# A change to a kernel

A Trainium2 kernel in raw Bass. Each change is traced through the code before it is run; then its result is given, and at the end why.

## The inputs

From the reference program:

~~~python
D_MODEL = 1024
BATCH = 1
SEQ = 512
DEPTH = 1
N_META = 16
BLOCK = 128
N_PAD = BLOCK - N_META
HG_HEADS = 4
HG_DK = 128
HG_DV = 128
HG_WIDTH = HG_HEADS * HG_DK
AT_QHEADS = 8
AT_KVHEADS = 2
AT_GROUP = AT_QHEADS // AT_KVHEADS
AT_HDIM = 64
AT_WIDTH = AT_QHEADS * AT_HDIM
AT_KV_WIDTH = AT_KVHEADS * AT_HDIM
WINDOW = 128
IN_COLS = 4 * HG_WIDTH + AT_WIDTH + 2 * AT_KV_WIDTH + 2 * D_MODEL
PK_HEADS = 8
N_KEYS = 128
N_EXPERTS = N_KEYS * N_KEYS
D_QUERY = 256
D_HALF = D_QUERY // 2
TOPK = 16
TOK_BLOCK = 256
EPS = 1e-6
kernel_name = "hybrid_hgrn2_swa_sink_peer_block"
_drawn_inputs = setup_inputs
def setup_inputs(seed: int = 0) -> dict:
    key = jax.random.key(seed)
    ks = jax.random.split(key, 17)
    f32 = jnp.float32
    nrm = lambda k, shape, s: jax.random.normal(k, shape, f32) * s
    return {
        "x": nrm(ks[0], (BATCH, SEQ, D_MODEL), 1.0),
        "meta_tokens": nrm(ks[1], (N_META, D_MODEL), 1.0),
        "mix_norm_g": 1.0 + nrm(ks[2], (DEPTH, D_MODEL), 0.02),
        "w_in": nrm(ks[3], (DEPTH, D_MODEL, IN_COLS), D_MODEL ** -0.5),
        "b_gate": nrm(ks[4], (DEPTH, 2 * D_MODEL), 0.02),
        "hg_lb_logits": nrm(ks[5], (DEPTH + 1, HG_WIDTH), 0.1),
        "hg_norm_g": 1.0 + nrm(ks[6], (DEPTH, HG_HEADS * HG_DV), 0.02),
        "attn_sinks": nrm(ks[7], (DEPTH, AT_QHEADS), 0.5),
        "w_branch_hg": nrm(ks[8], (DEPTH, HG_HEADS * HG_DV, D_MODEL), (HG_HEADS * HG_DV) ** -0.5),
        "w_branch_attn": nrm(ks[9], (DEPTH, AT_WIDTH, D_MODEL), AT_WIDTH ** -0.5),
        "w_out": nrm(ks[10], (DEPTH, D_MODEL, D_MODEL), D_MODEL ** -0.5),
        "ffn_norm_g": 1.0 + nrm(ks[11], (DEPTH, D_MODEL), 0.02),
        "peer_w_q": nrm(ks[12], (DEPTH, D_MODEL, PK_HEADS * D_QUERY), D_MODEL ** -0.5),
        "peer_subkeys": nrm(ks[13], (DEPTH, PK_HEADS, 2, N_KEYS, D_HALF), D_HALF ** -0.5),
        "peer_u": nrm(ks[14], (DEPTH, N_EXPERTS, D_MODEL), D_MODEL ** -0.5),
        "peer_v": nrm(ks[15], (DEPTH, N_EXPERTS, D_MODEL), 0.5),
        "final_norm_g": 1.0 + nrm(ks[16], (D_MODEL,), 0.02),
    }
def setup_inputs(seed=0):
    import zlib
    import numpy as np
    out = dict(_drawn_inputs(seed))
    spreads = {}
    factors = {'b_gate': 4.14, 'hg_norm_g': 2.715, 'attn_sinks': 61.629, 'final_norm_g': 8.19}
    for name, (base, spread) in spreads.items():
        noise = np.random.default_rng([zlib.crc32(name.encode()), seed]).standard_normal(out[name].shape)
        drawn = base * np.exp(spread * noise) if base else spread * noise
        out[name] = __import__('jax').numpy.asarray(drawn.astype(out[name].dtype))
    for name, factor in factors.items():
        out[name] = (out[name] * factor).astype(out[name].dtype)
    return out
~~~

## The kernel

This version passes the check below. Parts that the changes do not touch are left out, as marked.

~~~python
from contextlib import ExitStack
import concourse.bass as bass
from concourse import mybir
F32 = mybir.dt.float32
F32R = mybir.dt.float32r
U32 = mybir.dt.uint32
ALU = mybir.AluOpType
ACT = mybir.ActivationFunctionType
AX_X = mybir.AxisListType.X
P = 128
D = 1024
DC = D // P
TOK = 512
TT = TOK // P
META = 16
LEN = META + TOK
EPS = 1e-6
HH = 4
CH = 32
# ... lines 20 to 23 left out
AQ = 8
# ... lines 25 to 28 left out
RH = 8
RS = 2 * RH
NK = 128
TOP = 16
PAIRS = [TOP // (a + 1) for a in range(TOP)]
STARTS = [sum(PAIRS[:a]) for a in range(TOP)]
# ... lines 35 to 46 left out
DENSE = TOK - P
DTILES = TT - 1
GRP = 4
NGRP = NK // GRP
GT = 32
# ... lines 52 to 63 stand in the diff
GATES_HG = 6
GATES_MID = 16
GATES_AT = 8
assert NCH * GATES_HG + 2 * GATES_MID + TT * AQ * GATES_AT == N_GATE * 3 * DC
SPLIT = (("hi", "hi"), ("hi", "lo"), ("lo", "hi"))
def need(eng, semaphore, value):
    if not (isinstance(value, int) and value <= 0):
        eng.wait_ge(semaphore, value)
def gates_before(n):
    return NCH * GATES_HG + GATES_MID + min(n, TT * AQ) * GATES_AT + (GATES_MID if n > TT * AQ else 0)
# ... lines 74 to 80 stand in the diff
        self.eng, self.sem, self.count = eng, sem, 0
    def mark(self, ins):
        ins.then_inc(self.sem, 1)
        self.count += 1
        return self.count
    def done(self, ins):
        self.eng.wait_ge(self.sem, self.mark(ins))
    def until(self, count):
        self.eng.wait_ge(self.sem, count)
def build(nc, xT, x, params, sinks, ffn_g, final_g, wstream, uT, u, v, gates_dram, out):
    ctx = ExitStack()
    with ctx:
        BASE = 16512
        def at(name, shape, dt, offset):
            return nc.alloc_sbuf_tensor_at(name, shape, dt, offset=BASE + offset)
        def sem(name):
            return ctx.enter_context(nc.semaphore(name))
        C, A, B, Z, G0, RING, E, X = 0, 8192, 41984, 58880, 105344, 138112, 162688, 179584
        ident = at("ident", [P, P], F32, C)
        ones = at("ones", [P, P], F32, C + 512)
        iota = at("iota", [P, P], F32, C + 1024)
# ... lines 102 to 155 left out
        hT = {k: at("hT" + k, [P, DC, TOK], F32R, G0 + i * 16384) for i, k in enumerate(("hi", "lo"))}
        keys = {k: at("keys" + k, [P, RS, NK], F32R, E + 16384 + i * 8192) for i, k in enumerate(("hi", "lo"))}
        q2 = {k: at("q2" + k, [P, 2, TOK], F32R, A + i * 4096) for i, k in enumerate(("hi", "lo"))}
        score = at("score", [P, 2, TT, NK], F32, A + 8192)
        scut = at("scut", [P, 2, TT, NK], F32, A + 12288)
        top_v = at("top_v", [P, TT, RS, TOP], F32, A + 16384)
        top_i = at("top_i", [P, TT, RS, TOP], U32, A + 20480)
        top_f = at("top_f", [P, TT, RS, TOP], F32, A + 24576)
# ... lines 164 to 180 stand in the diff
        uraw = at("uraw", [P, 2, D], F32, RING)
        uw = {k: at("uw" + k, [P, 2, D], F32R, RING + 8192 + i * 8192) for i, k in enumerate(("hi", "lo"))}
        act0 = at("act0", [P, 18, DENSE], F32, 60416)
        act1 = at("act1", [P, 18, DENSE], F32, A)
        act2 = [at("act2", [P, DENSE], F32, 58880), at("act3", [P, DENSE], F32, E + 12288)]
        vraw = at("vraw", [P, 2, D], F32, E + 4096)
        vw = {k: at("vw" + k, [P, 2, D], F32R, 35840 + i * 8192) for i, k in enumerate(("hi", "lo"))}
        act_w = {k: at("aw" + k, [P, 2, DENSE], F32R, 52224 + i * 3072) for i, k in enumerate(("hi", "lo"))}
# ... lines 189 to 193 left out
        fin_sq = at("fin_sq", [P, D], F32, G0 + 20480)
        def stored_act(n):
            s = n % LAG
            return act0[:, s] if s < 18 else act1[:, s - 18] if s < 36 else act2[s - 36][:]
        ps = ctx.enter_context(nc.psum_tensor("ps", [P, 8, 512], F32))
        vec, poo = sem("vec"), sem("poo")
        names = """par_in acc_in fin_in consts xsq_ok xsum_ok sd_ok rstd_ok z_copied gate_copied zn_out yhi_ok y_ok w_hi w_lo w_used z_out
# ... lines 201 to 207 stand in the diff
        w_in, g_store, u_in, v_in, gm_in = ([sem(f"{n}{k}") for k in range(2)] for n in ("w_in", "g_store", "u_in", "v_in", "gm_in"))
# ... lines 209 to 214 stand in the diff
        def _(sp):
            sp.dma_start(par[:], params).then_inc(S["par_in"], 16)
            sp.dma_start(sink[:], sinks.to_broadcast([P, AQ])).then_inc(S["par_in"], 16)
            sp.dma_start(raw[:, 0, :], wstream[0]).then_inc(w_in[0], 16)
            for c in range(DC):
                sp.dma_start(xt[:, c, :], xT[:, c, :]).then_inc(xt_in[c], 16)
                if c == 1:
                    sp.dma_start(raw[:, c, :], wstream[c]).then_inc(w_in[c], 16)
            with sp.Fori(1, N_TILES // 2, 1) as it:
                for k in range(2):
                    sp.wait_ge(S["w_lo"], it * 2 + (k - 1))
                    sp.dma_start(raw[:, k, :], wstream[bass.ds(it * 2 + k, 1)].rearrange("o p d -> p (o d)")
                                 ).then_inc(w_in[k], 16)
            def load_u(n, block=None):
                sp.dma_start(uraw[:, n % 2, :], uT[n] if block is None else block).then_inc(u_in[n % 2], 16)
            for k in range(2):
                sp.wait_ge(S["w_lo"], N_TILES - 1 + k)
                load_u(k)
            with sp.Fori(1, U_TOP // 2 + 1, 1) as it:
                for k in range(2):
                    sp.wait_ge(S["u_lo"], it * 2 + (k - 1))
                    load_u(k, uT[bass.ds(it * 2 + k, 1)].rearrange("o p d -> p (o d)"))
            def next_u(n):
                sp.wait_ge(S["u_lo"], n - 1)
                load_u(n)
            def next_v(m):
                need(sp, S["v_lo"], m - 1)
                sp.dma_start(vraw[:, m % 2, :], v[m * P:(m + 1) * P]).then_inc(v_in[m % 2], 16)
# ... lines 243 to 267 stand in the diff
                    next_u(LAG + m + 4)
                if m + 4 < NK:
                    next_v(m + 4)
                if (m + 2) % GRP == GRP - 1 and (m + 2) // GRP + 2 < NGRP:
                    next_gates((m + 2) // GRP + 2)
                if m == NPAIR + 2:
                    sp.wait_ge(S["u_mm"], NK)
                    sp.dma_start(fin_g[:], final_g.to_broadcast([P, D])).then_inc(S["fin_in"], 16)
            for tt in range(TT):
                sp.wait_ge(S["fin_ok"], tt + 1)
                sp.dma_start(out[tt * P:(tt + 1) * P, :], fin_o[:, tt, :]).then_inc(S["stored"], 16)
            sp.wait_ge(S["stored"], 16 * TT)
        @block.gpsimd
        def _(pool):
# ... lines 282 to 300 left out
            def split_lo(n, k, dst):
                pool.wait_ge(S["w_hi"], n + 1)
                pool.tensor_tensor(dst["lo"], raw[:, k, :], dst["hi"].bitcast(F32), ALU.subtract).then_inc(S["w_lo"], 1)
# ... lines 304 to 307 left out
            def scale_blocks(first, last, dst, shift, copied, ok):
                with pool.Fori(first // 2, last // 2, 1) as it:
                    for k in range(2):
                        own = dst[:, bass.ds(it * 2 + (k - shift), 1)]
                        split_lo(it * 2 + (k + 2), k, slot(k))
                        pool.wait_ge(S[copied], it * 2 + (k + 1 - (T_GATE if dst is gates else 0)))
                        pool.tensor_tensor(own, own, rstd[:].unsqueeze(1), ALU.mult).then_inc(S[ok], 1)
# ... lines 315 to 328 left out
            def u_split(n):
                pool.wait_ge(S["u_hi"], n + 1)
                pool.tensor_tensor(uw["lo"][:, n % 2, :], uraw[:, n % 2, :], uw["hi"][:, n % 2, :].bitcast(F32),
                                   ALU.subtract).then_inc(S["u_lo"], 1)
            for n in range(U_TOP + 1):
                if n == 4:
                    pool.wait_ge(S["topf_ok"], 1)
                    pool.tensor_copy(step_f[:, :, :, 0:1], top_f[:, :, :, 0:1])
# ... lines 337 to 350 stand in the diff
            if n == 4:
                return avnat[:].rearrange("p t c -> p (t c)")
            return knat[:, n - 5, :] if n < 9 else kmeta[:]
        def transposed_src(n):
            dst = transposed_dst(n)
# ... lines 356 to 359 left out
        def _(act):
            def split_hi(n, k, dst=None):
# ... lines 362 to 366 left out
                act.activation(w["hi"][:, k, :] if dst is None else dst, raw[:, k, :], ACT.Copy).then_inc(S["w_hi"], 1)
            act.wait_ge(S["par_in"], 32)
            split_hi(0, 0)
            for c in range(DC):
                act.wait_ge(xt_in[c], 16)
                act.activation(y["hi"][:, c, :], xt[:, c, :], ACT.Copy, scale=mix_g[:, c:c + 1]).then_inc(S["yhi_ok"], 1)
# ... lines 373 to 376 left out
            act.activation(sd[:], ps[:, 4, :], ACT.Sqrt, bias=eps[:], scale=1.0 / D).then_inc(S["sd_ok"], 1)
# ... lines 378 to 380 left out
            act.activation(lbw[:, 3:5], lbw[:, 1:3], ACT.Exp).then_inc(S["lb_exp"], 1)
            def z_tiles(first, last, dst, shift, meta):
                with act.Fori(first // 2, last // 2, 1) as it:
                    for k in range(2):
                        own = bass.ds(it * 2 + (k - shift), 1)
                        act.wait_ge(S["w_used"], it * 2 + (k + 1))
                        if meta:
                            act.activation(znat[:, own, :], ps[0:META, 2 + k:3 + k, 0:P],
                                           ACT.Copy, scale=meta_sd[:, 1:2]).then_inc(S["zn_out"], 1)
# ... lines 390 to 392 left out
            def gate_out(t):
                act.wait_ge(S["w_used"], T_GATE + t + 1)
                act.activation(gates[:, t, :], ps[:, 2 + t % 2, :], ACT.Copy).then_inc(S["gate_copied"], 1)
# ... lines 396 to 428 left out
            def exponentials(n):
                s, lo = n % 2, P if n < AQ else 0
# ... lines 431 to 434 left out
            def turned(n):
                s, lo = n % 2, P if n < AQ else 0
# ... lines 437 to 468 left out
            act.dma_start(ffn_row[:], ffn_g.to_broadcast([P, D])).then_inc(S["ffn_in"], 16)
            act.dma_start(acc[:], x.rearrange("(t p) d -> p t d", p=P)).then_inc(S["acc_in"], 16)
            for c in range(DC):
# ... lines 472 to 475 left out
                act.activation(m["hi"][:, c, :], mtmp[:, c % 2, 0, :], ACT.Copy).then_inc(S["m_hi"], 1)
# ... lines 477 to 480 left out
            for tt in range(TT + 1):
                if tt < TT:
# ... lines 483 to 487 left out
                    act.activation(rowstat[:, 1, tt:tt + 1], rowstat[:, 0, tt:tt + 1], ACT.Sqrt, bias=eps[:],
                                   scale=1.0 / D).then_inc(S["ysd_ok"], 1)
# ... lines 490 to 495 left out
            def u_split(n, k):
                act.wait_ge(u_in[k], (n - k) * 8 + 16)
                need(act, S["u_mm"], n - 1)
                act.activation(uw["hi"][:, k, :], uraw[:, k, :], ACT.Copy).then_inc(S["u_hi"], 1)
            for n in range(RS + 1):
# ... lines 501 to 504 left out
                if n < RS:
                    act.wait_ge(S["w_used"], T_KEYS + n + 1)
                    need(act, S["s_mm"], n - 1)
                    act.activation(q2["hi"][:, n % 2, :], ps[:, n % 2, :], ACT.Copy).then_inc(S["q_hi"], 1)
                    if T_WQ + n + 2 < N_TILES:
                        split_hi(T_WQ + n + 2, n % 2)
                if n >= 1:
                    act.wait_ge(S["s_mm"], n)
                    need(act, S["s_used"], n - 2)
                    act.activation(score[:, (n - 1) % 2], ps[:, 2 + (n - 1) % 2, :].rearrange("p (t n) -> p t n", t=TT),
# ... lines 515 to 528 stand in the diff
            def squares(tt):
                act.activation(fin_sq[:], acc[:, tt, :], ACT.Square, accum_out=rowstat[:, 0, tt:tt + 1]).then_inc(S["fss_ok"], 1)
            def spread(tt):
                act.wait_ge(S["fss_ok"], tt + 1)
                act.activation(rowstat[:, 1, tt:tt + 1], rowstat[:, 0, tt:tt + 1], ACT.Sqrt, bias=eps[:],
                               scale=1.0 / D).then_inc(S["fsd_ok"], 1)
            def v_split(m):
                act.wait_ge(v_in[m % 2], m // 2 * 16 + 16)
                need(act, S["v_mm"], m - 1)
                act.activation(vw["hi"][:, m % 2, :], vraw[:, m % 2, :], ACT.Copy).then_inc(S["v_hi"], 1)
            def weight_hi(m):
                act.wait_ge(S["prod_ok"], m + 1)
                need(act, S["v_mm"], m - 1)
                act.activation(act_w["hi"][:, m % 2, :], prod[:, m % 2, :], ACT.Copy).then_inc(S["aw_hi"], 1)
            for n in range(U_TOP):
                if n == 2:
                    act.wait_ge(S["tops_ok"], RS)
# ... lines 546 to 570 stand in the diff
                u_split(n + 2, n % 2)
                gelu(n)
            for k in range(2):
                act.wait_ge(g_store[k], 16 * NPIECE // 2)
            weight_hi(0)
            weight_hi(1)
            summed = [next(vb for vb in range(NK) if items_before(vb + 1) >= DOTS * (c + 1)) for c in range(P // DOTS)]
            for vb in range(NK):
# ... lines 579 to 591 left out
                if vb == FIN_AT:
                    act.wait_ge(S["item_ok"], ITEMS)
                    act.wait_ge(S["u_mm"], NK)
# ... lines 595 to 601 left out
        def _(dve):
            chain = Chain(dve, vec)
            dve.wait_ge(S["w_hi"], 1)
            dve.tensor_tensor(w["lo"][:, 0, :], raw[:, 0, :], w["hi"][:, 0, :].bitcast(F32),
                              ALU.subtract).then_inc(S["w_lo"], 1)
# ... lines 607 to 609 left out
                dve.scalar_tensor_tensor(out=y["lo"][:, c, :], in0=xt[:, c, :], scalar=mix_g[:, c:c + 1],
                                         in1=y["hi"][:, c, :].bitcast(F32), op0=ALU.mult, op1=ALU.subtract
                                         ).then_inc(S["y_ok"], 1)
# ... lines 613 to 664 left out
            for c in range(NCH):
                if c * CH % P == 0:
# ... lines 667 to 669 left out
                    for r in range(P // CH):
                        own = slice(r * CH, (r + 1) * CH)
# ... lines 672 to 693 left out
            def logits(n):
                s, lo = n % 2, P if n < AQ else 0
# ... lines 696 to 704 left out
            def normalise(n):
                s, lo = n % 2, P if n < AQ else 0
# ... lines 707 to 710 left out
            def attention_lo(tt):
                own = slice(tt * P, (tt + 1) * P)
                dve.wait_ge(S["oat_hi"], tt + 1)
                dve.tensor_tensor(oat["lo"][:, :, own], ps[:, tt % 2, :].rearrange("p (c t) -> p c t", c=4),
                                  oat["hi"][:, :, own].bitcast(F32), ALU.subtract).then_inc(S["oat_ok"], 1)
            dve.wait_ge(S["consts"], 1)
            for n in range(TT * AQ + 1):
# ... lines 718 to 721 left out
                if 1 <= n <= HH * TT:
                    h, own = (n - 1) // TT, slice((n - 1) % TT * P, ((n - 1) % TT + 1) * P)
# ... lines 724 to 729 left out
                    dve.tensor_tensor(ohg["lo"][:, h, :], o_hg[:, h, :], ohg["hi"][:, h, :].bitcast(F32),
                                      ALU.subtract).then_inc(S["ohg_ok"], 1)
# ... lines 732 to 744 left out
                dve.tensor_tensor(m["lo"][:, c, :], mtmp[:, s, 0, :], m["hi"][:, c, :].bitcast(F32),
                                  ALU.subtract).then_inc(S["m_ok"], 1)
            dve.wait_ge(S["acc_in"], 16)
            dve.wait_ge(S["ffn_in"], 16)
            for tt in range(TT + 2):
                for n in (2 * tt, 2 * tt + 1) if tt < TT else ():
# ... lines 751 to 754 left out
                    own = acc[:, n // 2, n % 2 * 512:(n % 2 + 1) * 512]
# ... lines 756 to 761 left out
                for n in (2 * tt - 4, 2 * tt - 3) if tt >= 2 else ():
                    dve.wait_ge(S["ht_hi"], n + 1)
                    dve.tensor_tensor(turned_hT("lo", n), ps[:, n, :].rearrange("p (c t) -> p c t", c=4),
                                      turned_hT("hi", n).bitcast(F32), ALU.subtract).then_inc(S["ht_ok"], 1)
            def set_tops(n):
# ... lines 767 to 775 left out
                ins.then_inc(S["s_used"], 1)
                dve.wait_ge(S["s_used"], n + 1)
# ... lines 778 to 782 left out
                ins.then_inc(S["tops_ok"], 1)
            for n in range(RS + 1):
                if n < RS:
                    dve.wait_ge(S["q_hi"], n + 1)
                    dve.tensor_tensor(q2["lo"][:, n % 2, :], ps[:, n % 2, :], q2["hi"][:, n % 2, :].bitcast(F32),
                                      ALU.subtract).then_inc(S["q_ok"], 1)
# ... lines 789 to 800 left out
            bests = best[:].rearrange("p t h k -> p (t h) k")
# ... lines 802 to 804 left out
            for n in range(TT * RH):
                dve.max_index(pos_u[:, n, 0:8], bests[:, n, 0:8], cand[:, n, :])
            for n in range(TT * RH):
                ins = dve.match_replace(ccut[:, n, :], bests[:, n, 0:8], cand[:, n, :], LOWEST)
            chain.done(ins)
            for n in range(TT * RH):
                ins = dve.max(bests[:, n, 8:16], ccut[:, n, :])
            chain.done(ins)
# ... lines 813 to 871 stand in the diff
                                  ALU.subtract).then_inc(S["v_lo"], 1)
            def weigh(m):
                g = m // GRP
                if m % GRP == 0:
                    dve.wait_ge(gm_in[g % 2], g // 2 * 16 + 16)
                dve.wait_ge(S["gelu_ok"], m + 1)
                need(dve, S["aw_ok"], m - 1)
                dve.tensor_tensor(prod[:, m % 2, :].rearrange("p (c t) -> p c t", c=NPIECE),
                                  stored_act(m).rearrange("p (c t) -> p c t", c=NPIECE),
                                  gmat[:, g % 2, :, m % GRP, :], ALU.mult).then_inc(S["prod_ok"], 1)
            def weight_lo(m):
                dve.wait_ge(S["aw_hi"], m + 1)
                dve.tensor_tensor(act_w["lo"][:, m % 2, :], prod[:, m % 2, :], act_w["hi"][:, m % 2, :].bitcast(F32),
                                  ALU.subtract).then_inc(S["aw_ok"], 1)
            def item(q):
                row, k = rows[q % SLOTS], q % P
                dve.wait_ge(row_in[q % SLOTS], q // SLOTS * 16 + 16)
                if q < P:
                    dve.scalar_tensor_tensor(out=row[:], in0=row[:], scalar=1.0, in1=ynat[:, 0, :], op0=ALU.mult,
                                             op1=ALU.mult, accum_out=dots[:, k:k + 1]).then_inc(S["item_ok"], 1)
                else:
                    if k % DOTS == 0:
                        dve.wait_ge(S["dots_ok"], k // DOTS + 1)
                    if k:
                        dve.wait_ge(S["item_ok"], q)
                    dve.scalar_tensor_tensor(out=acc[:, 0, :], in0=row[:], scalar=pick_w[:, k:k + 1], in1=acc[:, 0, :],
                                             op0=ALU.mult, op1=ALU.add).then_inc(S["item_ok"], 1)
            def scaled(tt):
                if tt == 0:
                    dve.wait_ge(S["fin_in"], 16)
                dve.wait_ge(S["fsd_ok"], tt + 1)
# ... lines 903 to 955 stand in the diff
            for tt in range(1, TT):
                for j in (2 * tt - 2, 2 * tt - 1):
                    own = acc[:, tt, j % 2 * 512:(j % 2 + 1) * 512]
                    dve.wait_ge(S["o2_mm"], j + 1)
                    dve.tensor_tensor(own, own, ps[:, 2 + j, :], ALU.add).then_inc(S["o2_out"], 1)
# ... lines 961 to 964 left out
        def _(pe):
# ... lines 966 to 971 left out
            def project(k, rhs, dst):
                for c in range(DC):
                    own = parts(rhs, c, slice(META, LEN)) if rhs is y else parts(rhs, c)
                    ins = three(dst, parts(w, k, slice(c * P, (c + 1) * P)), own, c == 0, c == DC - 1)
                return ins
            def z_pair(it, meta=None):
                for k in range(2):
                    pe.wait_ge(S["w_lo"], it * 2 + (k + 1))
# ... lines 980 to 1094 left out
            def scores(n):
                tt, c, kv, s = n // AQ, n % AQ // 2, slice(n % 2 * HD, (n % 2 + 1) * HD), n % 2
                need(pe, S["amax"], n - 1)
                lo = P if tt == 0 else 0
# ... lines 1099 to 1177 left out
            def u_step(n, k, c):
                return three(ps[:, k, 0:DENSE], parts(uw, k, slice(c * P, (c + 1) * P)), parts(hT, c, slice(P, TOK)),
                             c == 0, c == DC - 1)
            def u_ready(n):
                pe.wait_ge(S["u_lo"], n + 1)
                need(pe, S["gelu_ok"], n - 1)
            def u_block(n, k):
                u_ready(n)
# ... lines 1186 to 1222 stand in the diff
                pe.wait_ge(S["v_lo"], m + 1)
                pe.wait_ge(S["aw_ok"], m + 1)
            def v_bank(k, j, first, last):
                return three(ps[:, 2 + j, :], parts(act_w, k, slice(j // 2 * P, (j // 2 + 1) * P)),
                             parts(vw, k, slice(j % 2 * 512, (j % 2 + 1) * 512)), first, last)
            def v_block(m, k, first=False):
# ... lines 1229 to 1248 left out
def kernel(x, meta_tokens, mix_norm_g, w_in, b_gate, hg_lb_logits, hg_norm_g, attn_sinks, w_branch_hg,
# ... lines 1250 to 1260 left out
    both = np.concatenate([a(meta_tokens), tokens], axis=0)
# ... lines 1262 to 1291 left out
    ins = [nc.dram_tensor(k, t.shape, F32, kind="ExternalInput").ap() for k, t in arrays.items()]
    gates_dram = nc.dram_tensor("gates_dram", [NGRP, P, NPIECE * GRP * GT], F32, kind="Internal").ap()
# ... lines 1294 to 1297 left out
~~~

## The check

Each version is built for the chip and then run in the instruction-level simulator with its race detector on. The run must end, and the outputs must be finite and agree with the reference within bounds. A version can fail by a data race, a semaphore race, a deadlock, NaN or inf, wrong values, a read of memory that it has not written, or a refusal by the build. The simulator fills memory that was never written with NaN and refuses most reads of bytes that still belong to an earlier tile.

## Change 1, to the kernel above

~~~diff
--- before.py
+++ after.py
@@ -52,12 +52,17 @@
 NPIECE = DENSE // GT
 BATCH = 8
 PB = GT // BATCH
-U_TOP = 22
+NBATCH = DENSE // BATCH
+FILL = (3, 3, 2)
+U_TOP = 18
+U_FILL = NBATCH // len(FILL)
 U_AFTER = 4
-LAG = U_TOP + NPIECE + U_AFTER
+LAG = U_TOP + U_FILL + U_AFTER
 NPAIR = NK - LAG
-TURNS_AT = U_TOP - 2
+SUMS_POS, SUMS_I, SUMS_J, TURN_J = U_TOP - 5, U_TOP - 3, U_TOP - 2, U_TOP - 1
 ITEMS = 2 * P
+ITEMS_FILL = NBATCH // PB
+ITEMS_FIRST = ITEMS_FILL + 4
 SLOTS = 4
 DOTS = 32
 FIN_AT = NK - 6
@@ -74,7 +79,7 @@
 def gate_blocks_done(first, last):
     return range(first // (3 * DC), last // (3 * DC))
 def items_before(m):
-    paired = 4 + (5 * min(m, NPAIR) + 1) // 2
+    paired = ITEMS_FIRST + (5 * min(m, NPAIR) + 1) // 2
     return min(ITEMS, paired + max(m - NPAIR, 0))
 class Chain:
     def __init__(self, eng, sem):
@@ -164,17 +169,22 @@
         step_f = at("step_f", [P, TT, RS, TOP], F32, A + 28672)
         cand = at("cand", [P, TT * RH, CAND], F32, A + 32768)
         ccut = at("ccut", [P, TT * RH, CAND], F32, A + 39168)
-        tmp = at("tmp", [P, 2, TT, RH, TOP], F32, A + 45568)
         best = at("best", [P, TT, RH, TOP], F32, E + 4096)
         pos_u = at("pos_u", [P, TT * RH, TOP], U32, E + 6144)
         ei = at("ei", [P, TT, RH, TOP], F32, E + 8192)
+        picks = TT * RH * TOP
+        steps = [at("steps0", [P, 14, picks], F32R, A), at("steps1", [P, 8, picks], F32R, A + 32768),
+                 at("steps2", [P, 8, picks], F32R, E + 16384)]
+        below = at("below", [P, 8, picks], F32R, E + 32768)
+        clip = at("clip", [P, picks], F32R, A + 49152)
+        identr = at("identr", [P, P], F32R, E + 49408)
         ej = at("ej", [P, TT, RH, TOP], F32, E + 12288)
         gate = at("gate", [P, TT, RH, TOP], F32, E + 14336)
-        tot = at("tot", [P, 2, TT * RH], F32, C + 3456)
-        gidx = at("gidx", [P, P], U32, C + 3712)
-        dots = at("dots", [P, P], F32, C + 4224)
-        pick_w = at("pick_w", [P, P], F32, C + 4736)
-        cols = at("cols", [P, 3, DENSE], F32, E + 36864)
+        tot = at("tot", [P, 2, TT * RH], F32, E + 49152)
+        gidx = at("gidx", [P, P], U32, C + 3456)
+        dots = at("dots", [P, P], F32, C + 3968)
+        pick_w = at("pick_w", [P, P], F32, C + 4480)
+        cols = at("cols", [P, 2, DENSE], F32, C + 4992)
         hot_i = at("hot_i", [P, 2, BATCH, NK], F32, 52224)
         hot_g = at("hot_g", [P, 2, BATCH, NK], F32, E + 4096)
         piece = [at("piece0", [P, NK, GT], F32, 35840), at("piece1", [P, NK, GT], F32, E + 16384)]
@@ -201,7 +211,8 @@
             gate_out lb_exp lb_max f_sig og_sig og_used hg_ok tr_mm tr_out_v tr_out_s upd_mm state_ok wsc_mm within_ok
             o_mm o_out osq_ok osum_mm osd_ok mt_mm mt_out gate_sig ohg_f ohg_hi ohg_ok asc_mm amax aexp anorm atr_mm atr_out apv_mm
             oat_hi oat_ok br_f m_hi m_ok acc_mm ffn_in acc_ok ss_ok ysd_ok ynat_ok ht_mm ht_hi ht_ok q_hi q_ok s_mm s_out
-            s_used tops_ok topf_ok step_ok cand_ok soft soft_exp gate_ok pairs_ok gidx_ok col_mm col_ok hot_ok g_mm g_out
+            s_used tops_ok topf_ok step_ok cand_ok soft soft_exp gate_ok pos_ok posb_mm isteps_ok jsteps_ok isum_mm jsum_mm ei_ok ej_ok gidx_ok
+            ei_mm gate_mm ej_mm cols_ok hot_ok g_mm g_out
             u_hi u_lo v_hi v_lo u_mm gelu_ok prod_ok aw_hi aw_ok v_mm o2_mm o2_out item_ok dots_gelu dots_ok
             fss_ok fsd_ok fin_ok stored"""
         S = {n: sem(n) for n in names.split()}
@@ -209,6 +220,11 @@
         row_in = [sem(f"row_in{s}") for s in range(SLOTS)]
         xt_in = [sem(f"xt_in{c}") for c in range(DC)]
         block = ctx.enter_context(nc.Block())
+        def step_of(c, a):
+            n = (c * TOP + a) % (2 * TOP - 2)
+            return steps[0][:, n] if n < 14 else steps[1][:, n - 14] if n < 22 else steps[2][:, n - 22]
+        def dense(t):
+            return t[:, 1:TT].rearrange("p t h k -> p (t h k)")
         def key_step(c, a):
             return step_f[:].rearrange("p t (h c) a -> p t h c a", c=2)[:, :, :, c, a:a + 1].to_broadcast([P, TT, RH, TOP])
         @block.sync
@@ -243,25 +259,23 @@
             def next_gates(g):
                 need(sp, S["prod_ok"], (g - 1) * GRP)
                 sp.dma_start(gmat[:, g % 2].rearrange("p c i t -> p (c i t)"), gates_dram[g]).then_inc(gm_in[g % 2], 16)
-            next_u(U_TOP + 2)
-            for c in range(NPIECE):
-                next_u(U_TOP + 3 + c)
-                sp.wait_ge(S["g_out"], (c + 1) * GT // 4)
-                sp.dma_start(gates_dram[:, :, c * GRP * GT:(c + 1) * GRP * GT].rearrange("g j r -> j g r"),
-                             piece[c % 2][:].rearrange("p (g i) t -> p g (i t)", i=GRP)).then_inc(g_store[c % 2], 16)
+            first = U_TOP + U_FILL + 2
+            for n in range(U_TOP + 2, first):
+                next_u(n)
             sp.wait_ge(S["g_mm"], DENSE // 4)
             next_v(0)
             next_v(1)
-            first = LAG - U_AFTER + 3
             next_u(first)
             next_u(first + 1)
             for k in range(2):
                 sp.wait_ge(g_store[k], 16 * NPIECE // 2)
             next_gates(0)
             next_gates(1)
+            for n in range(first + 2, LAG + 2):
+                next_u(n)
             next_v(2)
             next_v(3)
-            for n in range(first + 2, LAG + 4):
+            for n in range(LAG + 2, LAG + 4):
                 next_u(n)
             for m in range(NK):
                 if LAG + m + 4 < NK:
@@ -337,14 +351,20 @@
                     pool.tensor_tensor(step_f[:, :, :, 1:TOP], top_f[:, :, :, 1:TOP], top_f[:, :, :, 0:TOP - 1],
                                        ALU.subtract).then_inc(S["step_ok"], 1)
                 u_split(n)
-            pool.wait_ge(S["gidx_ok"], 1)
-            for q in range(ITEMS):
-                if q == 2:
-                    pool.wait_ge(S["hot_ok"], DENSE // BATCH)
+            def gather(q):
                 need(pool, S["item_ok"], q - SLOTS + 1)
                 pool.indirect_dma_start(out=rows[q % SLOTS][:], out_offset=None, in_=u if q < P else v,
                                         in_offset=bass.IndirectOffsetOnAxis(ap=gidx[:, q % P:q % P + 1], axis=0)
                                         ).then_inc(row_in[q % SLOTS], 16)
+            pool.wait_ge(S["gidx_ok"], 1)
+            asked = 0
+            for j in range(U_FILL):
+                for q in range(asked, min(SLOTS + len(FILL) * j // PB, ITEMS)):
+                    gather(q)
+                    asked = q + 1
+                u_split(U_TOP + 1 + j)
+            for q in range(asked, ITEMS):
+                gather(q)
         def transposed_dst(n):
             if n < 4:
                 return vnat[:, n, :]
@@ -515,14 +535,8 @@
                                    ACT.Copy).then_inc(S["s_out"], 1)
             def gelu(n):
                 act.wait_ge(S["u_mm"], n + 1)
-                if n == 18:
-                    act.wait_ge(S["cand_ok"], 1)
-                    act.wait_ge(S["step_ok"], 1)
                 if n == LAG - 2:
                     act.wait_ge(S["g_mm"], DENSE // 4)
-                if n == LAG - 1:
-                    act.wait_ge(S["gidx_ok"], 1)
-                    act.wait_ge(S["col_mm"], 2)
                 if n >= LAG:
                     act.wait_ge(S["prod_ok"], n - LAG + 1)
                 act.activation(stored_act(n), ps[:, n % 2, 0:DENSE], ACT.Gelu).then_inc(S["gelu_ok"], 1)
@@ -546,25 +560,41 @@
                     act.activation(top_f[:], top_i[:], ACT.Copy).then_inc(S["topf_ok"], 1)
                 if n == 12:
                     act.wait_ge(S["soft"], 1)
-                    act.activation(gate[:], best[:], ACT.Exp).then_inc(S["soft_exp"], 1)
-                if n == TURNS_AT:
-                    for q in (0, 2):
-                        act.wait_ge(S["col_mm"], q + 1)
-                        act.activation(cols[:, q, :], ps[:, 2 + q, 0:DENSE], ACT.Copy).then_inc(S["col_ok"], 1)
+                    act.activation(gate[:], gate[:], ACT.Exp).then_inc(S["soft_exp"], 1)
+                if n == SUMS_I:
+                    act.wait_ge(S["isum_mm"], 1)
+                    act.activation(dense(ei), ps[:, 6, P:TOK], ACT.Copy).then_inc(S["ei_ok"], 1)
+                if n == SUMS_J:
+                    act.wait_ge(S["jsum_mm"], 1)
+                    act.activation(dense(ej), ps[:, 7, P:TOK], ACT.Copy).then_inc(S["ej_ok"], 1)
+                if n == TURN_J:
+                    act.wait_ge(S["gate_mm"], 1)
+                    act.activation(cols[:, 1, :], ps[:, 4, 0:DENSE], ACT.Copy).then_inc(S["cols_ok"], 1)
+                    act.wait_ge(S["ej_mm"], 1)
+                    act.activation(cols[:, 0, :], ps[:, 5, 0:DENSE], ACT.Copy).then_inc(S["cols_ok"], 1)
                 if n < U_TOP - 1:
                     u_split(n + 2, n % 2)
                     gelu(n)
-            for c in range(NPIECE):
-                u_split(U_TOP + c + 1, (c + 1) % 2)
-                gelu(U_TOP + c - 1)
-                for q in range(GT // 4):
-                    act.wait_ge(S["g_mm"], c * (GT // 4) + q + 1)
-                    if q == 0:
+            for batch in range(NBATCH):
+                c, s = batch // PB, batch % PB
+                if batch % len(FILL) == 0:
+                    n = U_TOP + batch // len(FILL)
+                    u_split(n + 1, (n + 1) % 2)
+                    gelu(n - 1)
+                for q in range(2):
+                    act.wait_ge(S["g_mm"], 2 * batch + q + 1)
+                    if s == q == 0:
                         need(act, g_store[c % 2], c // 2 * 16)
-                    act.activation(piece[c % 2][:, :, q * 4:q * 4 + 4].rearrange("p i t -> p t i"),
-                                     ps[:, 4 + q % 4, :].rearrange("p (t i) -> p t i", t=4), ACT.Copy).then_inc(S["g_out"], 1)
-            for n in range(U_TOP + NPIECE - 1, LAG):
-                if n == U_TOP + NPIECE + 1:
+                    t = s * BATCH + q * 4
+                    act.activation(piece[c % 2][:, :, t:t + 4].rearrange("p i t -> p t i"),
+                                   ps[:, 4 + batch % 2 * 2 + q, :].rearrange("p (t i) -> p t i", t=4), ACT.Copy
+                                   ).then_inc(S["g_out"], 1)
+                if s == PB - 1:
+                    act.wait_ge(S["g_out"], (c + 1) * 2 * PB)
+                    act.dma_start(gates_dram[:, :, c * GRP * GT:(c + 1) * GRP * GT].rearrange("g j r -> j g r"),
+                                  piece[c % 2][:].rearrange("p (g i) t -> p g (i t)", i=GRP)).then_inc(g_store[c % 2], 16)
+            for n in range(U_TOP + U_FILL - 1, LAG):
+                if n == U_TOP + U_FILL + 1:
                     act.wait_ge(g_store[0], 16 * NPIECE // 2)
                     v_split(0)
                     v_split(1)
@@ -813,59 +843,45 @@
             for n in range(TT * RH):
                 ins = dve.max_index(pos_u[:, n, 8:16], bests[:, n, 8:16], ccut[:, n, :])
             ins.then_inc(S["cand_ok"], 1)
-            chain.done(dve.tensor_copy(tot[:, 0, :], bests[:, :, 0]))
-            dve.tensor_tensor(bests, bests, tot[:, 0, :].unsqueeze(2).to_broadcast([P, TT * RH, TOP]),
-                              ALU.subtract).then_inc(S["soft"], 1)
-            grid = lambda bank: ps[:, bank, :].rearrange("p (t h k) -> p t h k", t=TT, h=RH)
-            pos, posb, sum_i, sum_j = (grid(bank) for bank in range(4, 8))
+            gs = gate[:].rearrange("p t h k -> p (t h) k")
             dve.wait_ge(S["cand_ok"], 1)
-            whole = dve.tensor_copy(pos, pos_u[:].rearrange("p (t h) k -> p t h k", t=TT))
-            chain.done(whole)
-            at_b = chain.mark(dve.tensor_scalar(posb, pos, float(STARTS[RH]), None, ALU.min))
+            dve.tensor_tensor(gs, bests, bests[:, :, 0:1].to_broadcast([P, TT * RH, TOP]), ALU.subtract).then_inc(S["soft"], 1)
+            grid = lambda t: t.rearrange("p (t h k) -> p t h k", t=TT, h=RH)
+            pos, posb = grid(ps[:, 4, :]), grid(ps[:, 5, :])
+            flat_pos = pos_u[:].rearrange("p n k -> p (n k)")
+            dve.tensor_copy(identr[:], ident[:])
+            chain.done(dve.tensor_copy(ps[:, 4, :], flat_pos))
+            dve.tensor_scalar(clip[:], ps[:, 4, :], float(STARTS[RH]), None, ALU.min)
+            for a in range(1, RH + 1):
+                ins = dve.tensor_scalar(below[:, a - 1, :], ps[:, 4, :], float(STARTS[a]), -float(PAIRS[a - 1]),
+                                        ALU.is_ge, ALU.mult)
+            ins.then_inc(S["pos_ok"], 1)
             dve.wait_ge(S["step_ok"], 1)
-            at_i = chain.mark(dve.tensor_copy(sum_i, key_step(0, 0)))
-            at_j = chain.mark(dve.tensor_copy(sum_j, key_step(1, 0)))
-            for a in range(1, TOP):
-                step = chain.mark(dve.scalar_tensor_tensor(out=tmp[:, 0], in0=pos, scalar=float(STARTS[a]),
-                                                           in1=key_step(0, a), op0=ALU.is_ge, op1=ALU.mult))
-                if a <= RH:
-                    back = chain.mark(dve.tensor_scalar(tmp[:, 1], pos, float(STARTS[a]), float(PAIRS[a - 1]),
-                                                        ALU.is_ge, ALU.mult))
-                chain.until(max(step, at_i))
-                at_i = chain.mark(dve.tensor_tensor(ei[:] if a == TOP - 1 else sum_i, sum_i, tmp[:, 0], ALU.add))
-                if a <= RH:
-                    chain.until(max(back, at_b))
-                    at_b = chain.mark(dve.tensor_tensor(posb, posb, tmp[:, 1], ALU.subtract))
-                chain.until(max(at_i, at_b))
-            for b in range(1, TOP):
-                s = b % 2
-                step = chain.mark(dve.scalar_tensor_tensor(out=tmp[:, s], in0=posb, scalar=float(b), in1=key_step(1, b),
-                                                           op0=ALU.is_ge, op1=ALU.mult))
-                chain.until(max(step, at_j))
-                at_j = chain.mark(dve.tensor_tensor(ej[:] if b == TOP - 1 else sum_j, sum_j, tmp[:, s], ALU.add))
-            chain.until(at_j)
-            flat_tile = lambda t: t[:, 0].rearrange("p h k -> p (h k)")
-            dve.scalar_tensor_tensor(out=gidx[:], in0=flat_tile(ei), scalar=float(NK), in1=flat_tile(ej),
-                                     op0=ALU.mult, op1=ALU.add).then_inc(S["gidx_ok"], 1)
+            for a in range(TOP):
+                ins = dve.scalar_tensor_tensor(out=grid(step_of(0, a)), in0=pos, scalar=float(STARTS[a]),
+                                               in1=key_step(0, a), op0=ALU.is_ge, op1=ALU.mult)
+            ins.then_inc(S["isteps_ok"], 1)
             dve.wait_ge(S["soft_exp"], 1)
-            gs = gate[:].rearrange("p t h k -> p (t h) k")
             chain.done(dve.tensor_reduce(tot[:, 0, :], gs, AX_X, ALU.add))
             chain.done(dve.reciprocal(tot[:, 1, :], tot[:, 0, :]))
             dve.tensor_tensor(gs, gs, tot[:, 1, :].unsqueeze(2).to_broadcast([P, TT * RH, TOP]),
                               ALU.mult).then_inc(S["gate_ok"], 1)
-            dve.wait_ge(S["col_mm"], 2)
-            dve.tensor_copy(cols[:, 1, :], ps[:, 3, 0:DENSE]).then_inc(S["col_ok"], 1)
+            dve.wait_ge(S["posb_mm"], 1)
+            for b in range(TOP):
+                if b == TOP - 2:
+                    dve.wait_ge(S["isum_mm"], 1)
+                ins = dve.scalar_tensor_tensor(out=grid(step_of(1, b)), in0=posb, scalar=float(b), in1=key_step(1, b),
+                                               op0=ALU.is_ge, op1=ALU.mult)
+            ins.then_inc(S["jsteps_ok"], 1)
+            chain.done(dve.tensor_copy(ps[:, 3, 0:P], iota[:]))
+            dve.wait_ge(S["jsum_mm"], 1)
+            chain.done(dve.tensor_copy(pick_w[:], ps[:, 7, 0:P]))
+            dve.scalar_tensor_tensor(out=gidx[:], in0=ps[:, 6, 0:P], scalar=float(NK), in1=pick_w[:],
+                                     op0=ALU.mult, op1=ALU.add).then_inc(S["gidx_ok"], 1)
             def u_split(n):
                 dve.wait_ge(S["u_hi"], n + 1)
                 dve.tensor_tensor(uw["lo"][:, n % 2, :], uraw[:, n % 2, :], uw["hi"][:, n % 2, :].bitcast(F32),
                                   ALU.subtract).then_inc(S["u_lo"], 1)
-            def u_quarter(n, s):
-                own = slice(s * D // 4, (s + 1) * D // 4)
-                dve.wait_ge(S["u_hi"], n + 1)
-                ins = dve.tensor_tensor(uw["lo"][:, n % 2, own], uraw[:, n % 2, own], uw["hi"][:, n % 2, own].bitcast(F32),
-                                        ALU.subtract)
-                if s == 3:
-                    ins.then_inc(S["u_lo"], 1)
             def v_split(m):
                 dve.wait_ge(S["v_hi"], m + 1)
                 dve.tensor_tensor(vw["lo"][:, m % 2, :], vraw[:, m % 2, :], vw["hi"][:, m % 2, :].bitcast(F32),
@@ -903,53 +919,60 @@
                 chain.done(dve.reciprocal(rowstat[:, 2, tt:tt + 1], rowstat[:, 1, tt:tt + 1]))
                 dve.scalar_tensor_tensor(out=fin_o[:, tt, :], in0=acc[:, tt, :], scalar=rowstat[:, 2, tt:tt + 1],
                                          in1=fin_g[:], op0=ALU.mult, op1=ALU.mult).then_inc(S["fin_ok"], 1)
-            dve.wait_ge(S["col_ok"], 3)
-            dve.wait_ge(S["u_lo"], U_TOP + 1)
-            for batch in range(DENSE // BATCH):
-                s = batch % 2
+            every = iota[:].unsqueeze(1).to_broadcast([P, BATCH, NK])
+            dve.wait_ge(S["ei_mm"], 1)
+            for batch in range(NBATCH):
+                s, first = batch % 2, batch * BATCH
                 need(dve, S["g_mm"], 2 * (batch - 1))
+                dve.tensor_tensor(hot_i[:, s], every, ps[:, 2, first:first + BATCH].unsqueeze(2).to_broadcast([P, BATCH, NK]),
+                                  ALU.is_equal)
+                if batch == 0:
+                    dve.wait_ge(S["cols_ok"], 2)
                 for t in range(BATCH):
-                    own = slice(batch * BATCH + t, batch * BATCH + t + 1)
-                    dve.tensor_scalar(hot_g[:, s, t, :], iota[:], cols[:, 1, own], cols[:, 2, own], ALU.is_equal, ALU.mult)
-                    ins = dve.tensor_scalar(hot_i[:, s, t, :], iota[:], cols[:, 0, own], None, ALU.is_equal)
+                    own = slice(first + t, first + t + 1)
+                    ins = dve.tensor_scalar(hot_g[:, s, t, :], ps[:, 3, 0:P], cols[:, 0, own], cols[:, 1, own],
+                                            ALU.is_equal, ALU.mult)
                 ins.then_inc(S["hot_ok"], 1)
-                u_quarter(U_TOP + 1 + batch // PB, batch % PB)
-            after = U_TOP + NPIECE + 1
+                if batch % PB == PB - 1:
+                    item(batch // PB)
+            after = U_TOP + U_FILL + 1
+            dve.wait_ge(S["u_lo"], after)
             u_split(after)
+            item(ITEMS_FILL)
+            item(ITEMS_FILL + 1)
             u_split(after + 1)
             v_split(0)
+            u_split(after + 2)
             v_split(1)
-            u_split(after + 2)
-            item(0)
-            item(1)
+            item(ITEMS_FILL + 2)
             u_split(after + 3)
             weigh(0)
             weigh(1)
+            weight_lo(0)
             u_split(after + 4)
-            weight_lo(0)
             weight_lo(1)
-            item(2)
-            item(3)
+            weigh(2)
+            item(ITEMS_FILL + 3)
             summed = [next(vb for vb in range(NK) if items_before(vb + 1) >= DOTS * (c + 1)) for c in range(P // DOTS)]
             for vb in range(NK):
                 first, last = items_before(vb), items_before(vb + 1)
-                middle = (first + last) // 2
+                middle = (first + last) // 2 if vb < NPAIR else first
                 if LAG + vb + 2 < NK:
                     u_split(LAG + vb + 2)
                 for q in range(first, middle):
                     item(q)
                 if vb + 2 < NK:
                     v_split(vb + 2)
-                    weigh(vb + 2)
+                    weight_lo(vb + 2)
+                if vb + 3 < NK:
+                    weigh(vb + 3)
                 for q in range(middle, last):
                     item(q)
-                if vb + 2 < NK:
-                    weight_lo(vb + 2)
                 if vb - 2 in summed:
                     c = summed.index(vb - 2)
                     own = slice(c * DOTS, (c + 1) * DOTS)
                     dve.wait_ge(S["dots_gelu"], c + 1)
-                    dve.tensor_tensor(pick_w[:, own], dots[:, own], flat_tile(gate)[:, own], ALU.mult
+                    dve.tensor_tensor(pick_w[:, own], dots[:, own], gate[:, 0].rearrange("p h k -> p (h k)")[:, own], ALU.mult
                                       ).then_inc(S["dots_ok"], 1)
                 if vb == FIN_AT:
                     scaled(0)
@@ -1186,37 +1209,55 @@
                 for c in range(DC):
                     ins = u_step(n, k, c)
                 ins.then_inc(S["u_mm"], 1)
-            for n in range(TURNS_AT):
-                u_block(n, n % 2)
-            for q, (t, ok) in enumerate(((ei, "gidx_ok"), (ej, "gidx_ok"), (gate, "gate_ok"))):
-                pe.wait_ge(S[ok], 1)
+            def added(bank, tiles):
+                for i, t in enumerate(tiles):
+                    ins = pe.matmul(ps[:, bank, :], identr[:], t, start=i == 0, stop=i == len(tiles) - 1)
+                return ins
+            def turned_picks(bank, t):
                 for tt in range(1, TT):
-                    ins = pe.transpose(ps[:, 2 + q, (tt - 1) * P:tt * P], t[:, tt].rearrange("p h k -> p (h k)"), ident[:])
-                ins.then_inc(S["col_mm"], 1)
-            for n in range(TURNS_AT, U_TOP):
+                    ins = pe.transpose(ps[:, bank, (tt - 1) * P:tt * P], t[:, tt].rearrange("p h k -> p (h k)"), ident[:])
+                return ins
+            for n in range(U_TOP):
+                if n == SUMS_POS:
+                    pe.wait_ge(S["pos_ok"], 1)
+                    added(5, [clip[:]] + [below[:, a - 1, :] for a in range(1, RH + 1)]).then_inc(S["posb_mm"], 1)
+                if n == SUMS_I:
+                    pe.wait_ge(S["isteps_ok"], 1)
+                    added(6, [step_of(0, a) for a in range(TOP)]).then_inc(S["isum_mm"], 1)
+                if n == SUMS_J:
+                    pe.wait_ge(S["jsteps_ok"], 1)
+                    added(7, [step_of(1, b) for b in range(TOP)]).then_inc(S["jsum_mm"], 1)
+                    pe.wait_ge(S["ei_ok"], 1)
+                    turned_picks(2, ei).then_inc(S["ei_mm"], 1)
+                    pe.wait_ge(S["gate_ok"], 1)
+                    turned_picks(4, gate).then_inc(S["gate_mm"], 1)
+                if n == TURN_J:
+                    pe.wait_ge(S["ej_ok"], 1)
+                    turned_picks(5, ej).then_inc(S["ej_mm"], 1)
                 u_block(n, n % 2)
             def gate_matrices(it):
-                for c in range(2):
-                    for s in range(PB):
-                        batch = it * (2 * PB) + (c * PB + s)
-                        pe.wait_ge(S["hot_ok"], batch + 1)
-                        for q in range(2):
-                            bank = 4 + s % 2 * 2 + q
-                            need(pe, S["g_out"], it * (4 * PB) + (2 * (c * PB + s) + q - 3))
-                            for t in range(4):
-                                ins = pe.matmul(ps[:, bank, t * P:(t + 1) * P], hot_g[:, s % 2, q * 4 + t, :],
-                                                hot_i[:, s % 2, q * 4 + t, :], start=True, stop=True)
-                            ins.then_inc(S["g_mm"], 1)
-                        if s == 0:
-                            u_ready(it * 2 + (U_TOP + c))
-                        for chunk_ in (2 * s, 2 * s + 1):
-                            ins = u_step(None, c, chunk_)
-                    ins.then_inc(S["u_mm"], 1)
-            pe.wait_ge(S["col_ok"], 3)
+                for own in range(len(FILL) * PB):
+                    batch, c, s = it * (len(FILL) * PB) + own, own // len(FILL), own % len(FILL)
+                    pe.wait_ge(S["hot_ok"], batch + 1)
+                    for q in range(2):
+                        bank = 4 + own % 2 * 2 + q
+                        need(pe, S["g_out"], it * (2 * len(FILL) * PB) + (2 * own + q - 3))
+                        for t in range(4):
+                            ins = pe.matmul(ps[:, bank, t * P:(t + 1) * P], hot_g[:, own % 2, q * 4 + t, :],
+                                            hot_i[:, own % 2, q * 4 + t, :], start=True, stop=True)
+                        ins.then_inc(S["g_mm"], 1)
+                    if s == 0:
+                        u_ready(it * PB + (U_TOP + c))
+                    for chunk_ in range(sum(FILL[:s]), sum(FILL[:s + 1])):
+                        ins = u_step(None, c % 2, chunk_)
+                    if s == len(FILL) - 1:
+                        ins.then_inc(S["u_mm"], 1)
+            pe.wait_ge(S["cols_ok"], 2)
+            pe.wait_ge(S["gidx_ok"], 1)
             gate_matrices(0)
-            with pe.Fori(1, NPIECE // 2, 1) as it:
+            with pe.Fori(1, NPIECE // len(FILL), 1) as it:
                 gate_matrices(it)
-            for n in range(U_TOP + NPIECE, LAG):
+            for n in range(U_TOP + U_FILL, LAG):
                 u_block(n, n % 2)
             pe.wait_ge(S["g_out"], DENSE // 4)
             def v_ready(m):
~~~

### Trace

1. Inventory of the diff.
 - Constants: NBATCH=48, FILL=(3,3,2), U_TOP=18, U_FILL=16, LAG=38, NPAIR=90. Turn points are 13, 15, 16 and 17. ITEMS_FILL=12, ITEMS_FIRST=16.
 - SBUF: `tmp` goes; `steps0..2`, `below`, `clip`, `identr` arrive; `tot`, `gidx`, `dots`, `pick_w`, `cols` move.
 - Semaphores: pos_ok, posb_mm, isteps/jsteps, isum/jsum, ei_ok, ej_ok, ei/ej/gate_mm and cols_ok replace pairs_ok, col_mm and col_ok.
 - SP: u, v and gate loads reordered, piece stores dropped.
 - Pool: gathers interleaved with splits 19..34.
 - ACT: exp in place, ei/ej/cols copies, 48-batch loop, piece stores.
 - DVE: sums leave for PE; iota goes to bank 3; items during the fill; weigh one block earlier.
 - PE: identity sums in banks 5, 6, 7; turns in 2, 4, 5; fill in groups of 3, 3, 2 chunks.

2. Space. The highest new tile is `identr`: 16512+162688+49408+512 = 229120, under 229376. `tot` is E+49152..49408 and `identr` starts at 49408. In C, gidx is 3456..3968, dots ..4480, pick_w ..4992, cols ..8064, under A=8192. Other owners of C and of E+32768 upward are in lines left out.

3. Step tiles. `step_of` uses modulo 30: i takes 0..15, j takes 16..29, 0, 1. Are tiles 0 and 1 overwritten too early? At b=14, `dve.wait_ge(S["isum_mm"], 1)` closes it. steps0 covers q2..top_f. Pool's reads of top_f end with step_ok, which DVE awaits. `key_step` reads step_f at A+28672..32768, between steps0 and steps1. steps1 covers cand/ccut, whose readers end at cand_ok. steps2 covers keys, whose last score results DVE has already consumed.

4. Values. Old posb was min(pos, STARTS[8]) minus PAIRS[a-1] where pos>=STARTS[a]. `clip` plus eight `below` tiles gives the same sum, and all terms are small integers. The identity matmul has 128 by 128 stationary and 512 columns, one bank. `start=i == 0` and the last stop form one group per bank. ei and ej likewise sum 16 integer tiles.

5. Operands. gidx takes one PSUM input (`ps[:, 6, 0:P]`) and pick_w from SBUF. hot_i takes iota and bank 2. hot_g takes bank 3 with scalars from SBUF cols. Each has at most one PSUM tensor input, and PSUM writes are fp32. Pool touches no PSUM.

6. Waits by hand, top phase. ACT n=12 waits soft, which DVE issues before needing ACT's exp. PE n=13 waits pos_ok; DVE then needs step_ok, soft_exp and posb_mm. PE n=15 waits isteps_ok, issued before DVE waits posb_mm. ACT n=15 waits isum_mm, raised ahead of u_block(15). PE n=16 waits jsteps_ok, then ei_ok from ACT n=15 and gate_ok. ACT n=16 waits jsum_mm, then supplies ej_ok; PE n=17 turns ej. ACT n=17 waits gate_mm and ej_mm, and gives cols_ok=2. No cycle.

7. Bank reuse. Bank 4: DVE's last pos read precedes jsteps_ok, and the gate turn follows. Bank 5: the posb reads end by jsteps_ok, before the ej turn. Fill matmuls enter 4..7 after `cols_ok` 2 and `gidx_ok` 1; ei_ok and ej_ok were awaited too. Bank 3 has DVE alone.

8. Banks 6 and 7 with two readers: does anything separate ACT from DVE? After jsum_mm, ACT reads `ps[:, 7, P:TOK]` while DVE reads `ps[:, 7, 0:P]`; no wait separates them. Bank 6 has the same pair: ei_ok is awaited by PE after jsum_mm, not by DVE. Columns are disjoint and both only read. The Trainium skill's PSUM page says even two reads by different engines on one bank and quadrant can raise a collision on silicon. As memory accesses, no byte is written by either, so an ordering detector over reads and writes has no conflicting pair. This remains an open hazard.

9. Overlays in the fill. hot_g (E+4096..12288) covers best, pos_u and ei; DVE waits ei_mm before it. hot_i (52224..60416) covers steps1's end and clip; ei_mm follows jsum_mm and posb_mm. piece0 (35840..52224) covers step_f and steps1, and ACT writes it after g_mm. gelu(18) writes act1 over steps0 after u_mm 19, itself behind gidx_ok. gelu(36) waits g_mm 96 for hot_i. gelu(37) covers ej, already past ej_mm. The removed gelu waits are covered.

10. Fill counts. Batch 0: PE g_out need ≤0, then u 18, chunks 0..2; batch 2 ends u 18 with chunks 6, 7. ACT batch 3 splits u 20, needing u_mm 19, already possible. Fori it=1: batch 12, g_out ≥ 24-3 = 21, u 22, buffer 0. Last it=3, own=11: batch 47, g_mm 96, u 33. Banks follow batch%2 on both sides since 12 is even. For piece c, ACT waits its own g_out (c+1)*8 before the DMA, and rewrites after g_store c//2*16. Totals are 96 each.

11. Splits and gathers. Pool does u 0..18 then 19..34; DVE waits u_lo 35 and continues 35..39, then 40+vb. ACT hi: up to 18, then 19..34, then 35..39. Pool at j gathers q<4+3j//4; the largest needs item_ok 3j//4, done by DVE batch ≤3j-1, which needs PE only through batch 3j-3. For j=15, gather 14 needs item_ok 11, the item at batch 43, while u 33 begins at batch 45. It advances. The old hot_ok wait at q==2 is gone; `cols` has moved to C, but the row addresses are left out.

12. Tail. SP loads u 20..35, then v 0, 1, u 36, 37, gates, u 38, 39, v 2, 3, u 40, 41; the waits u_lo 37, 38, 39, 40 are met by DVE's 36..39. DVE's u_split(37) before v_split(1) needs ACT's later hi, and ACT's v_split(1) does not need DVE's lo. weigh(2) needs aw_ok 1, after weight_lo(0). At vb, weight_lo(vb+2) precedes weigh(vb+3), whose need is vb+2. gates 2 waits prod_ok 4, reached at vb=0; weigh(8) comes at vb=5.

13. Items. 16 before vb 0; items_before(45)=129, so item 128 runs at vb=44, with dots_ok 1 from vb 8. items_before(90)=241, reaching 256 at 105, before FIN_AT=122. Every dots_ok comes well before its reader.

14. Weighing. The riskiest new access is the pair of reads in banks 6 and 7. No write is unordered there: `pe.wait_ge(S["gidx_ok"], 1)` with ei_ok and ej_ok guards the next writer. Left-out addresses remain a lesser doubt. All counts and traced overlays hold, so the forecast is a pass, with a bank conflict as the main alternative.

Verdict before the run: it passes the check (chance of passing: 66 in 100).

### Result

The version failed with a data race.

~~~text
PsumBankConflict: PSUM bank conflict (core 0): Activation READ(ps) and the earlier DVE READ(ps) both use PSUM bank 7, partitions 0-31, and nothing orders them: the earlier instruction is DVE instruction #942 and engine Activation is only synchronized with DVE instructions through #940.
Prior Instruction I-6166 : DVE TensorCopy wait:S[jsum_mm]>=1 out=[dt.float32@pick_w_132_set:[[128, 128], [1, 128]]] in=[dt.float32@ps_set+3584:[[4096, 128], [1, 128]]]  update:S[vec]++1
Current Instruction I-3107 : ACT Activation wait:S[jsum_mm]>=1 out=[dt.float32@ej_127_set+128:[[512, 128], [1, 384]]] in=[dt.float32@ps_set+3712:[[4096, 128], [1, 384]], 0, 1, 0] func=ActivationFunctionType.Copy  update:S[ej_ok]++1
~~~

## Trying a fix

Step 8 found this fault: DVE's `pick_w` TensorCopy and ACT's `ej` Activation both read bank 7 behind only `jsum_mm`. ACT has seen DVE through #940, not #942. Bank 6 has the same gap. DVE must await `ei_ok` and `ej_ok`.

~~~diff
--- before.py
+++ after.py
@@ -876,4 +876,6 @@
             chain.done(dve.tensor_copy(ps[:, 3, 0:P], iota[:]))
             dve.wait_ge(S["jsum_mm"], 1)
+            dve.wait_ge(S["ei_ok"], 1)
+            dve.wait_ge(S["ej_ok"], 1)
             chain.done(dve.tensor_copy(pick_w[:], ps[:, 7, 0:P]))
             dve.scalar_tensor_tensor(out=gidx[:], in0=ps[:, 6, 0:P], scalar=float(NK), in1=pick_w[:],
~~~

Both DVE reads now follow ACT's completed copies out of banks 6 and 7. The new waits close no cycle: ACT reaches `ej_ok` with u blocks through 15 and `jsum_mm`, all of which need DVE only through `jsteps_ok`. No count or address changes. The remaining risk is a second fault hidden behind this one, likely in the left-out row addresses or the later fill overlays; a pass is more likely. Chance of passing: 76 in 100.

The patched version passed the check.

The run confirms that with the two waits the check passes; the patched version was not run on a chip. The patch cures the fault. DVE gives up overlapping its two reads with ACT's copies. "DVE must await" names one repair: ACT could instead wait for `gidx_ok` before its bank 7 copy, but that orders bank 7 alone, and DVE's read of bank 6 and ACT's `ei` copy would still need an order. No run tested that repair, or either wait alone. The fault that the forecast feared in the left-out row addresses was a guess, because those lines are not printed.

## Why change 1 failed

PSUM is judged by bank and 32-partition quadrant, two reads by different engines included; the Trainium skill's PSUM page gives that rule. Disjoint columns do not help, and one PE semaphore awaited by both readers orders neither against the other. Before the change DVE computed these sums itself, with no ACT reader of banks 6 and 7 in that phase.

On a chip, overlapping reads raise `PSUM_COLLISION`, status 1004, and mostly return wrong data. The shared trigger makes overlap likely, though this kernel was not run there.

The trace in hindsight. Step 8 went wrong. It found both pairs and cited the rule that reads collide, then wrote "an ordering detector over reads and writes has no conflicting pair". That applied a byte-level test to PSUM without support, and the result reports the bank conflict as a data race. The printed lines were enough to forecast a failure.

Step 14 repeated the error, saying "No write is unordered there" and closing the risk with the PE wait on `gidx_ok`. That wait protects the next writer and does not separate the two readers. Recounted, these numbers hold: `identr` ends at 229120, gather 14 needs `item_ok` 11, `items_before(45)` is 129 and `items_before(90)` is 241. The patched version orders both pairs that step 8 named.

To carry over. When a change lets two engines touch one PSUM bank and quadrant, look for an order between the two accesses, direct or through another engine. A matmul semaphore that each reader awaits does not give it, in bank 7 or in bank 6, unless PE awaited the other reader's access before that matmul. Disjoint columns and the absence of a write do not make the pair safe.
